# A change to a kernel

A Trainium2 kernel in raw Bass. Each change is traced through the code before it is run; then its result is given, and at the end why.

## The inputs

From the reference program:

~~~python
D_MODEL = 1024
BATCH = 1
SEQ = 256
DEPTH = 2
N_MIXERS = 2
N_ATTN_LAYERS = (DEPTH + 1) // 2
N_CONV_LAYERS = DEPTH // 2
N_HEADS = 8
QK_NOPE_DIM = 128
QK_ROPE_DIM = 64
QK_HEAD_DIM = QK_NOPE_DIM + QK_ROPE_DIM
V_HEAD_DIM = 128
Q_LORA_RANK = 768
KV_LORA_RANK = 256
ROPE_THETA = 10000.0
Q_BLOCK = 128
CONV_WIDTH = 31
CONV_DIM = D_MODEL
N_EXPERTS = 16
N_GROUPS = 4
EXPERTS_PER_GROUP = N_EXPERTS // N_GROUPS
TOP_K = 2
EXPERT_FF = 512
NORM_EPS = 1e-6
kernel_name = 'hybrid_mla_conformer_grouped_moe'
~~~

The reference program's inputs, by name, type and shape:

~~~text
x: float32 [1, 256, 1024]
c: float32 [1, 1024]
positions: int32 [1, 256]
ada_w: float32 [2, 1024, 6144]
ada_b: float32 [2, 6144]
norm1_g: float32 [2, 1024]
norm2_g: float32 [2, 1024]
mla_w_dqkv: float32 [1, 1024, 1088]
mla_q_norm_g: float32 [1, 768]
mla_w_uq: float32 [1, 768, 1536]
mla_kv_norm_g: float32 [1, 256]
mla_w_ukv: float32 [1, 256, 2048]
mla_qk_q_g: float32 [1, 192]
mla_qk_k_g: float32 [1, 192]
mla_w_o: float32 [1, 1024, 1024]
conv_pw1_w: float32 [1, 1024, 2048]
conv_pw1_b: float32 [1, 2048]
conv_dw_w: float32 [1, 31, 1024]
conv_dw_b: float32 [1, 1024]
conv_ln_g: float32 [1, 1024]
conv_ln_b: float32 [1, 1024]
conv_pw2_w: float32 [1, 1024, 1024]
conv_pw2_b: float32 [1, 1024]
router_w: float32 [1024, 16]
router_bias: float32 [16]
moe_w_gate: float32 [2, 16, 1024, 512]
moe_w_up: float32 [2, 16, 1024, 512]
moe_w_down: float32 [2, 16, 512, 1024]
~~~

## The kernel

This version passes the check below. Parts that the changes do not touch are left out, as marked.

~~~python
from contextlib import ExitStack
import concourse.bass as bass
from concourse import mybir
P = 128
D = 1024
T = 256
KD = D // P
NT = T // P
HEADS = 8
PAIRS = HEADS // 2
NOPE = 128
ROPE = 64
# ... lines 13 to 18 left out
TAPS = 31
PADL = TAPS - 1
# ... lines 21 to 31 left out
PIECE = 2048
PBUF = 3
# ... lines 34 to 48 left out
for _name, _n in (("ident", P), ("ones", P), ("before", P), ("causal", 3 * P), ("rot", P), ("iota", SLOTS),
# ... lines 50 to 55 left out
ACT = mybir.ActivationFunctionType
AX = mybir.AxisListType.X
F32 = mybir.dt.float32
I32 = mybir.dt.int32
F32R = mybir.dt.float32r
TWO_PI = 6.283185307179586
PI_A = 6.28125
# ... lines 63 to 72 stand in the diff
def unit_plan():
    def ada(*a):
        return [("ada", i) for i in a]
# ... lines 76 to 82 stand in the diff
    ctx = ExitStack()
    with ctx:
        def sb(name, shape, dt=F32):
            return ctx.enter_context(nc.sbuf_tensor(name, shape, dt))
        def sem(name):
            return ctx.enter_context(nc.semaphore(name))
        PS = ctx.enter_context(nc.psum_tensor("ps", [P, 8, 512], F32))
        ring = [sb(f"ring{s}", [P, SLOT_F]) for s in range(RING)]
        piece_hi = [sb(f"piece_hi{s}", [P, PIECE], F32R) for s in range(PBUF)]
        piece_lo = [sb(f"piece_lo{s}", [P, PIECE], F32R) for s in range(PBUF)]
        RX = sb("acts_split", [P, 2 * KD * T], F32R)
        XT = sb("XT", [P, KD, T])
# ... lines 95 to 98 left out
        mods = sb("mods", [P, 2, 48])
# ... lines 100 to 106 left out
        WORK = sb("work", [P, NWORK])
        def view(at, *shape, of=None):
            n = 1
            for s in shape:
                n *= s
            v = (WORK if of is None else of)[:, at:at + n]
            if len(shape) == 2:
                v = v.rearrange("p (a b) -> p a b", b=shape[1])
            if len(shape) == 3:
# ... lines 116 to 121 stand in the diff
        latT = view(3072, 9, T)
        kn = view(5376, HEADS, T)
        kr = view(3072, PAIRS, T)
        vt = view(7424, NT, HEADS * VD)
        qn = view(9472, HEADS, T)
        qr = view(11520, PAIRS, T)
        sin_t, cos_t = view(12544, T), view(12800, T)
        ropetmp = view(13056, 2, T)
        krope = view(13568, T)
        posi = krope.bitcast(I32)
        kq_rstd = view(13824, 16)
        attn_s = view(0, 2, 3 * P)
        attn_p = view(768, 2, 3 * P)
        attn_pt = view(1536, 2, 3 * P)
        attn_sm = view(2304, 2, 8)
        hgT = view(0, KD, SLOTS + P)
        yT = view(5120, KD, SLOTS + P)
        small = view(5120, 2048)
        wperm = view(7168, NT, SLOTS)
        ysl = view(0, SB, D)
        wpT = view(10240, SB, T)
        sg = view(11264, FF)
        act = view(11776, FF)
        yb = view(12288, D)
        perm = view(0, NT, SLOTS, of=piece_hi[PBUF - 1])
        hch, hcl = view(0, KD, P, of=RX), view(KD * P, KD, P, of=RX)
        aTh, aTl = view(2048, KF, P, of=RX), view(2560, KF, P, of=RX)
        htokh, htokl = view(0, NT, D, of=RX), view(2048, NT, D, of=RX)
        upad = view(2048, KD, PADL + T)
        cacc = view(4352, KD, T)
        sig = view(6400, 4, T)
        diag = view(7424, 2, PE_TAPS, P)
        gate_bias = view(7424 + 2 * PE_TAPS * P, KD)
        hflat = hT[:].rearrange("p k t -> p (k t)")
        def ada_acc(a):
            if a in POOL_ADA:
                return pool_acc[:, POOL_ADA.index(a) % 2, :]
# ... lines 159 to 164 left out
        ident, ones = con_("ident"), con_("ones")
# ... lines 166 to 176 left out
        resid = sem("residual_updated")
        norm_sq, norm_sum, norm_root, norm_scaled, h_ready, xh_ready, xl_ready = sems(
            "norm_sq norm_sum norm_root norm_scaled h_ready xh_ready xl_ready")
# ... lines 180 to 200 left out
        ysl_done, ysl_stored, moe_done = sems("ysl_done ysl_stored moe_done")
# ... lines 202 to 204 left out
        pieces = [[(u, i) for u in units[ph] if u[0] != "ada" for i in range(pieces_of(u))] for ph in (0, 1)]
        def unit_shape(kind, i):
            if kind == "dqkv":
                return (KD, (512, 576)[i])
            return {"ada": (KD, 512), "ukv": (2, 2048), "uq": (KQ, 512), "wo": (KD, 512), "pw1": (KD, 512),
# ... lines 210 to 213 left out
        def unit_source(kind, i):
            if kind == "ada":
                l, j = divmod(i, 12)
                return ada_w[l].rearrange("(k p) n -> p k n", p=P)[:, :, j * 512:(j + 1) * 512]
            w = {"dqkv": w_dqkv, "ukv": w_ukv, "uq": w_uq, "wo": w_o, "pw1": pw1, "pw2": pw2}[kind]
# ... lines 219 to 228 left out
        def piece_bufs(n, k, w):
            return tuple(x[n % PBUF][:, 0:k * w].rearrange("p (k n) -> p k n", n=w) for x in (piece_hi, piece_lo))
        def mixer_piece(mx, n):
            (kind, i), j = pieces[mx][n]
            raw = piece_raw(kind, i, j)
            if raw.shape[2] == ROPE:
                raw = raw.unsqueeze(2).to_broadcast([P, KD, 2, ROPE])
                hi, lo = (x.rearrange("p k (a n) -> p k a n", n=ROPE) for x in piece_bufs(n, KD, P))
            else:
                hi, lo = piece_bufs(n, raw.shape[1], raw.shape[2])
            return raw, hi, lo, (kind, i), j
        def moe_piece(j, i, end=False):
# ... lines 241 to 246 left out
            b = (i if j[0] is None and j[1] == 1 else i + 2) % (2 * PBUF)
            at = (b % 2) * (PIECE // 2)
            hi, lo = (x[b // 2][:, at:at + PIECE // 2].rearrange("p (k n) -> p k n", n=512)
                      for x in (piece_hi, piece_lo))
            return raw, hi, lo
# ... lines 252 to 263 left out
        def after(j, n=1):
# ... lines 265 to 270 left out
        def _(sp):
            def wait_consumed(mx, n):
                ph = 2 * mx
                us = units[mx]
                if us[n][0] == "ada" and us[n][1] in POOL_ADA:
                    sp.wait_ge(pool_used[mx], sum(u[0] == "ada" and u[1] in POOL_ADA for u in us[:n + 1]))
                else:
                    sp.wait_ge(raw_used[mx], sum(not (u[0] == "ada" and u[1] in POOL_ADA) for u in us[:n + 1]))
            def mixer_units(mx):
# ... lines 280 to 282 left out
                for n, (kind, i) in enumerate(units[mx]):
# ... lines 284 to 288 left out
                    if kind == "pw1":
                        src = pw1.rearrange("(k p) (h n) -> h p k n", p=P, h=2)[:, :, :, 256 * i:256 * i + 256]
# ... lines 291 to 295 left out
                    if not mx and n == 0:
                        sp.dma_start(XT[:], xT).then_inc(x_in, 16)
# ... lines 298 to 316 left out
                def step(j, final=False):
                    def expert(j):
                        return sp.value_load(tab[0:1, l, bass.ds(nth(j), 1)] if j[0] is not None else
                                             tab[0:1, l, j[1]:j[1] + 1], min_val=0, max_val=E - 1)
                    if not final:
                        e = expert(after(j))
                    for i in range(3):
                        if (i == 2 and j[0] is None and j[1] == 1) or (i < 2 and final):
                            continue
                        if i == 2:
                            e = expert(j)
                        for half in range(2):
                            sp.wait_ge(lo_ready[2 * l + 1], upto(j, 4 * i + 2 * half + 1))
                            expert_unit(l, e, i, half)
# ... lines 331 to 340 left out
            for k in range(0, KD, 2):
                sp.wait_ge(resid, 3 * KD + k + 2)
                sp.dma_start(out[:, k:k + 2, :], XT[:, k:k + 2, :]).then_inc(stored, 16)
            sp.wait_ge(stored, 16 * (KD // 2))
        def wait_unit(eng, mx, u):
            n = at_of[u]
            per = [2 if v[0] == "pw1" else 1 for v in units[mx]]
# ... lines 348 to 350 left out
        def _(pe):
            mm = nc.tensor.matmul
            tr = nc.tensor.transpose
            def mm3(dst, lhs, rhs, start, stop):
                mm(dst, lhs[0], rhs[0], start=start, stop=False)
                mm(dst, lhs[1], rhs[0], start=False, stop=False)
                return mm(dst, lhs[0], rhs[1], start=False, stop=stop)
            def ada(i):
                a = ADA_ORDER[i]
                if a in POOL_ADA:
                    pe.wait_ge(ada_pooled, POOL_ADA.index(a) + 1)
                else:
                    pe.wait_ge(ada_summed, DVE_ADA.index(a) + 1)
                group = [g for g, (first, _) in enumerate(ADA_GROUPS) if first == i]
                if group and group[0]:
                    pe.wait_ge(ada_stored, group[0])
                for m in range(4):
                    ins = mm(PS[:, 7, 4 * a + m:4 * a + m + 1], ada_acc(a)[:, m * P:(m + 1) * P], ones[:, 0:1],
                             start=True, stop=True)
                ins.then_inc(ada_done, 1)
            def norm_sums(n):
# ... lines 372 to 378 stand in the diff
                n = item[0]
                item[0] += 1
                if n >= 4:
                    pe.wait_ge(item_stored, n - 3)
                return n % 4
            def piece_in(ph, n):
                pe.wait_ge(lo_ready[ph], n + 1)
            def lat():
                for n in range(5):
                    hi, lo = piece_bufs(n, KD, 256 if n < 4 else P)
# ... lines 389 to 393 left out
                    for m in range(2 if n < 4 else 1):
                        for k in range(KD):
# ... lines 396 to 398 left out
                            if n < 4:
                                ins = mm3(PS[:, b, m * T:(m + 1) * T],
                                          (hi[:, k, m * P:(m + 1) * P], lo[:, k, m * P:(m + 1) * P]), x,
                                          k == 0, k == KD - 1)
                            else:
                                ins = mm3(PS[:, 4, 0:T], (hi[:, k, :], lo[:, k, :]), x, k == 0, k == KD - 1)
# ... lines 405 to 408 left out
                for m in range(KQ):
                    mm(PS[:, 5, 0:T], ones, sq[:, m, :], start=(m == 0), stop=(m == KQ - 1))
                for m in range(KKV):
                    ins = mm(PS[:, 5, T:2 * T], ones, sq[:, KQ + m, :], start=(m == 0), stop=(m == KKV - 1))
                ins.then_inc(lat_sum, 1)
                pe.wait_ge(kpe_scaled, 1)
                mm(PS[:, 6, 0:T], con_("rot"), ropetmp[:, 1, :], start=True, stop=True).then_inc(kpe_rot, 1)
            def kv_piece(half):
                n = 5 + half
                _, hi, lo, _, _ = mixer_piece(0, n)
# ... lines 419 to 422 left out
                for pair in range(2):
                    b = item_bank()
                    for a in range(2):
                        c = 256 * (2 * pair + a)
                        for k in range(KKV):
                            ins = mm3(PS[:, b, a * T:(a + 1) * T], (hi[:, k, c:c + NOPE], lo[:, k, c:c + NOPE]),
                                      lat(k, slice(0, T)), k == 0, k == KKV - 1)
                    ins.then_inc(item_done, 1)
                for t in range(NT):
                    b = item_bank()
                    for k in range(KKV):
                        w = [x[:, k, :].rearrange("p (h c) -> p h c", c=256)[:, :, NOPE:] for x in (hi, lo)]
# ... lines 435 to 439 left out
            def q_piece(i):
                n = 7 + i
                _, hi, lo, _, _ = mixer_piece(0, n)
# ... lines 443 to 446 left out
                for a in range(2):
                    for k in range(KQ):
                        ins = mm3(PS[:, b, a * T:(a + 1) * T], (hi[:, k, a * P:(a + 1) * P], lo[:, k, a * P:(a + 1) * P]),
# ... lines 450 to 453 left out
            def k_stats():
                pe.wait_ge(item_stored, 13)
                pe.wait_ge(krope_ready, 1)
                for h in range(HEADS):
                    mm(PS[0:HEADS, 5, 0:T], con_("hsel", HEADS, HEADS * h), sq[:, h, :], start=(h == 0), stop=False)
                mm(PS[0:HEADS, 5, 0:T], con_("kpesel", HEADS), kpe_sq, start=False, stop=True).then_inc(k_sum, 1)
            def k_broadcast():
                pe.wait_ge(k_recip, 1)
                for i in range(PAIRS):
                    if i >= 2:
                        pe.wait_ge(bc_used, i - 1)
                    for a in range(2):
                        row = con_("ident", 1, 2 * i + a, HEADS).to_broadcast([HEADS, P])
                        ins = mm(PS[:, 5 + i % 2, a * T:(a + 1) * T], row, rstd[0:HEADS, 0:T], start=True, stop=True)
                    ins.then_inc(bc_done, 1)
            def q_stats():
                pe.wait_ge(item_stored, 19)
                pe.wait_ge(bc_used, PAIRS)
                for h in range(HEADS):
                    mm(PS[0:HEADS, 5, 0:T], con_("hsel", HEADS, HEADS * h), sq[:, h, :], start=(h == 0), stop=False)
                for g in range(PAIRS):
                    ins = mm(PS[0:HEADS, 5, 0:T], con_("psel", HEADS, HEADS * g), sq_rope[:, g, :], start=False,
                             stop=(g == PAIRS - 1))
                ins.then_inc(q_sum, 1)
                for i in range(2):
                    for a in range(2):
                        ins = mm(PS[:, i, a * T:(a + 1) * T], con_("rot"), qr[:, 2 * i + a, :], start=True, stop=True)
# ... lines 481 to 486 left out
            def attn_scores(h):
# ... lines 488 to 494 left out
                for qb, at, n in ((0, 0, P), (1, P, 2 * P)):
                    q = slice(qb * P, (qb + 1) * P)
                    mm(b[:, at:at + n], qn[:, h, q], kn[:, h, 0:n], start=True, stop=False)
                    ins = mm(b[:, at:at + n], qr[r, g, q], kr[r, g, 0:n], start=False, stop=True)
                ins.then_inc(s_done, 1)
            def attn_values(h):
# ... lines 501 to 513 left out
                mm(b[:, 0:T], vt[:, 0, h * VD:(h + 1) * VD], pt[:, 0:T], start=True, stop=False)
                mm(b[:, P:T], vt[:, 1, h * VD:(h + 1) * VD], pt[:, T:T + P], start=False,
                   stop=True).then_inc(o_done, 1)
            def project(mx, first, free):
                for i in range(4):
                    if mx == 0 and i:
                        ada(13 + i)
                    _, hi, lo, _, _ = mixer_piece(mx, first + i)
                    piece_in(2 * mx, first + i)
                    for m in range(2):
                        for k in range(KD):
                            if i == 0 and m == 0:
                                free(k)
                            ins = mm3(PS[:, i, m * T:(m + 1) * T],
                                      (hi[:, k, m * P:(m + 1) * P], lo[:, k, m * P:(m + 1) * P]),
# ... lines 529 to 532 left out
            def mixer0():
# ... lines 534 to 536 left out
                for a in range(4):
                    ada(a)
                lat()
                kv_piece(0)
                ada(4)
                kv_piece(1)
                ada(5)
                k_stats()
                for i in range(6):
# ... lines 546 to 548 left out
                    if i:
                        ada(5 + i)
                q_stats()
                for h in range(HEADS):
# ... lines 553 to 555 left out
                    if h in (2, 5):
                        ada(11 + h // 3)
                attn_values(HEADS - 1)
                ada(13)
                project(0, 13, lambda k: pe.wait_ge(ol_ready, k + 1))
            def conv(c):
                pe.wait_ge(diag_ready, c + 1)
                pe.wait_ge(glu_ready, c + 1)
                if c >= 2:
                    pe.wait_ge(conv_ready, c // 2 * 2)
                for j in range(PE_TAPS):
                    ins = mm(PS[:, 5 + c % 2, 0:T], diag[:, c % 2, j, :], upad[:, c, j:j + T], start=(j == 0),
                             stop=(j == PE_TAPS - 1))
                ins.then_inc(conv_pe, 1)
            def mixer1():
                norm_sums(2)
                for n in range(8):
                    i, half = divmod(n, 2)
                    _, hi, lo, _, _ = mixer_piece(1, n)
# ... lines 575 to 578 left out
                    for m in range(2):
                        for k in range(KD):
                            if n == 0 and m == 0:
                                pe.wait_ge(xl_ready, 4 + k // 2 + 1)
                            ins = mm3(PS[:, b, m * T:(m + 1) * T],
                                      (hi[:, k, m * P:(m + 1) * P], lo[:, k, m * P:(m + 1) * P]),
                                      (xh[:, k, :], xl[:, k, :]), k == 0, k == KD - 1)
# ... lines 586 to 601 stand in the diff
                ins.then_inc(ln_sum, 1)
                for k in range(KD):
# ... lines 604 to 609 stand in the diff
                if l == 0:
                    ada(17)
                norm_sums(n)
                if l == 0:
                    ada(18)
                for t in range(NT):
                    for k in range(KD):
                        if t == 0:
                            pe.wait_ge(h_ready, 8 * n + k + 1)
                        ins = mm(PS[:, 0, t * E:(t + 1) * E], hT[:, k, t * P:(t + 1) * P],
# ... lines 620 to 632 left out
                mm(b[:, 0:E], con_("before"), picks[0], start=True, stop=True)
                mm(b[:, E:2 * E], con_("before"), picks[1], start=True, stop=False)
                mm(b[:, E:2 * E], ones, picks[0], start=False, stop=True)
                for t in range(NT):
                    ins = mm(b[0:E, 64:64 + P], picks[t], ones, start=(t == 0), stop=(t == NT - 1))
# ... lines 638 to 641 left out
                mm(b[:, 0:E], c16, con_("tri16", E, 0, E), start=True, stop=True)
                mm(b[0:E, 64:65], con_("tri16", E, 0, E), c16[:, 0:1], start=True, stop=True)
                mm(b[0:E, 65:66], con_("tri16", E, 0, E), n16, start=True, stop=True).then_inc(offs_done, 1)
                pe.wait_ge(slots_ready, l + 1)
                mm(PS[0:1, 3, 0:NTAB], ones[0:E, 0:1], small[0:E, 1024:1024 + NTAB], start=True,
# ... lines 647 to 649 left out
                for k in range(KD):
# ... lines 651 to 655 left out
                    for t in range(NT):
                        mm(PS[:, banks[k % 4], :], htokh[:, t, c], perm[:, t, :], start=(t == 0), stop=False)
                        ins = mm(PS[:, banks[k % 4], :], htokl[:, t, c], perm[:, t, :], start=False,
# ... lines 659 to 678 left out
                def gate_up(j, first, second=False):
# ... lines 680 to 682 left out
                    for i in range(8):
# ... lines 684 to 686 left out
                        if i == 6 and not (first or second):
                            y_turn(after(j, -2))
                        _, hi, lo = moe_piece(j, i)
                        pe.wait_ge(lo_ready[ph], upto(j, i))
                        for k in range(2):
                            kk = 2 * q + k
                            ins = mm3(PS[:, u, :], (hch[:, kk, :], hcl[:, kk, :]), (hi[:, k, :], lo[:, k, :]),
# ... lines 694 to 700 left out
                def down(j, of, end=False):
                    for i in range(4):
                        half, q = divmod(i, 2)
                        p = i if end else i + 8
                        _, hi, lo = moe_piece(j, p, end)
# ... lines 706 to 708 left out
                        for k in (2 * q, 2 * q + 1):
                            ins = mm3(PS[:, 3 + half, :], (aTh[:, k, :], aTl[:, k, :]), (hi[:, k % 2, :], lo[:, k % 2, :]),
# ... lines 711 to 736 left out
                for k in range(KD):
                    for s in range(SB):
                        ins = mm(PS[:, k // 2, (k % 2) * T:(k % 2 + 1) * T], ysl[:, s, k * P:(k + 1) * P],
                                 wpT[:, s, :], start=(s == 0), stop=(s == SB - 1))
                    if k % 2:
                        ins.then_inc(moe_done, 1)
            mixer0()
            moe(0)
            mixer1()
            moe(1)
        @block.scalar
        def _(act_e):
            A = nc.scalar.activation
            act_e.wait_ge(eps_ready, 2)
# ... lines 751 to 764 stand in the diff
                act_e.wait_ge(mods_ready, n + 1)
                for k in range(KD):
                    if k % 2 == 0 and n % 2 == 0 and k:
                        split_pair(hT, h_ready, KD * n, k // 2 - 1)
                    act_e.wait_ge(norm_scaled, 4 * n + k // 2 + 1)
                    A(hT[:, k, :], hT[:, k, :], ACT.Identity, bias=mods[:, l, 24 * w + k:24 * w + k + 1],
                      scale=gsc[:, n, k:k + 1]).then_inc(h_ready, 1)
                if n % 2 == 0:
                    split_pair(hT, h_ready, KD * n, 3)
            def split_pair(src, done, base, i):
                act_e.wait_ge(done, base + 2 * i + 2)
                A(xh[:, 2 * i:2 * i + 2, :], src[:, 2 * i:2 * i + 2, :], ACT.Copy).then_inc(xh_ready, 1)
            def hi(mx, n):
                raw, h, _, u, _ = mixer_piece(mx, n)
                wait_unit(act_e, mx, u)
                if n >= PBUF:
                    act_e.wait_ge(piece_used[2 * mx], n - PBUF + 1)
                elif mx:
                    act_e.wait_ge(piece_used[1], upto((inner_blocks(act_e, 0), 4), 3))
                A(h, raw, ACT.Copy).then_inc(hi_ready[2 * mx], 1)
            def root_of(dst, src, n):
                return A(dst, src, ACT.Sqrt, bias=eps[0:dst.shape[0], 0:1], scale=1.0 / n)
            def two(b):
                return PS[:, b, :].rearrange("p (a t) -> p a t", t=T)
            def store_lat(n):
                act_e.wait_ge(item_done, n + 1)
                if n < 4:
                    A(latT[:, 2 * n:2 * n + 2, :], two(n), ACT.Copy)
                    A(sq[:, 2 * n:2 * n + 2, :], two(n), ACT.Square).then_inc(item_stored, 1)
                else:
                    A(latT[:, 8, :], PS[:, 4, 0:T], ACT.Copy)
                    A(kpe_sq, PS[:, 4, 0:T], ACT.Square).then_inc(item_stored, 1)
            def store_k(n, pair):
# ... lines 798 to 801 left out
                A(kn[:, ks, :], two(n % 4), ACT.Identity, scale=vcol("gk_nope"))
                A(sq[:, ks, :], two(n % 4), ACT.Square).then_inc(item_stored, 1)
            def store_v(n, t, half):
                act_e.wait_ge(item_done, n + 1)
                A(vt[:, t, half * 512:(half + 1) * 512], PS[:, n % 4, :], ACT.Copy).then_inc(item_stored, 1)
            def store_q(i):
                n = 13 + i
                act_e.wait_ge(item_done, n + 1)
                if i == 0:
                    act_e.wait_ge(k_sum, 1)
                g = i % 4
                dst, s, gain = ((qn[:, 2 * g:2 * g + 2, :], sq[:, 2 * g:2 * g + 2, :], "gq_nope") if i < 4 else
                                (qr[:, 2 * g:2 * g + 2, :], sq_rope[:, 2 * g:2 * g + 2, :], "gq_rope"))
                A(dst, two(n % 4), ACT.Identity, scale=vcol(gain))
# ... lines 816 to 823 stand in the diff
                        hi(0, n + 3)
                act_e.wait_ge(lat_sum, 1)
                root_of(root[:, 0:T], PS[:, 5, 0:T], QR).then_inc(lat_root, 1)
                root_of(root[:, T:2 * T], PS[:, 5, T:2 * T], KVR).then_inc(lat_root, 1)
                act_e.wait_ge(angles, 2)
                A(sin_t, sin_t, ACT.Sin).then_inc(tables, 1)
                A(cos_t, cos_t, ACT.Sin, bias=eps[:, 1:2], scale=-1.0).then_inc(tables, 1)
                for i in (3, 0, 1, 2):
                    act_e.wait_ge(lat_ready, {3: 1, 0: 2, 1: 3, 2: 4}[i])
                    A(xh[:, 2 * i:2 * i + 2, :], latT[:, 2 * i:2 * i + 2, :], ACT.Copy).then_inc(lath_ready, 1)
                hi(0, 7)
                n = 5
                for half in range(2):
# ... lines 837 to 842 left out
                    if half == 0:
                        hi(0, 8)
                act_e.wait_ge(k_sum, 1)
                root_of(root[0:HEADS, 0:T], PS[0:HEADS, 5, 0:T], QK).then_inc(k_root, 1)
                hi(0, 9)
                for i in range(6):
                    if i < 3:
                        hi(0, 10 + i)
# ... lines 851 to 854 left out
                for h in range(HEADS):
# ... lines 856 to 859 left out
                    for i, (at, n) in enumerate(((0, P), (P, 2 * P))):
                        A(attn_p[:, h % 2, at:at + n], attn_s[:, h % 2, at:at + n], ACT.Exp,
                          bias=sm[:, 2 + i:3 + i], accum_out=sm[:, 4 + i:5 + i]).then_inc(p_exp, 1)
                    act_e.wait_ge(pt_done, h + 1)
                    if h >= 2:
                        act_e.wait_ge(o_done, h - 1)
                    A(attn_pt[:, h % 2, :], PS[:, 2 + h % 2, 0:3 * P], ACT.Copy).then_inc(pt_stored, 1)
                    act_e.wait_ge(o_done, h + 1)
                    A(xh[:, h, :], PS[:, 5 + h % 2, 0:T], ACT.Copy).then_inc(oh_ready, 1)
                for n in range(13, 17):
# ... lines 870 to 881 stand in the diff
                        if c >= 4:
# ... lines 883 to 888 stand in the diff
                    act_e.wait_ge(ln_centred, i + 1)
                    A(sq[:, 2 * i:2 * i + 2, :], cacc[:, 2 * i:2 * i + 2, :], ACT.Square).then_inc(ln_sq, 1)
                act_e.wait_ge(ln_var, 1)
                A(root[:, 0:T], PS[:, 5, 0:T], ACT.Sqrt, bias=eps[:, 0:1], scale=1.0 / D).then_inc(ln_root, 1)
                for k in range(KD):
                    act_e.wait_ge(ln_scaled, k // 2 + 1)
                    A(cacc[:, k, :], cacc[:, k, :], ACT.Silu, bias=vcol("ln_b", k),
# ... lines 896 to 903 stand in the diff
                act_e.wait_ge(logits_done, l + 1)
                A(small[:, 0:2 * E], PS[:, 0, 0:2 * E], ACT.Sigmoid).then_inc(scores_ready, 1)
                for i in range(4):
                    t, half = divmod(i, 2)
                    act_e.wait_ge(htok_done, 4 * l + i + 1)
                    A(htokh[:, t, half * 512:(half + 1) * 512], PS[:, 5 + i % 2, :],
                      ACT.Copy).then_inc(htokh_ready, 1)
                def hi_m(j, i, end=False):
# ... lines 912 to 915 left out
                    if j[0] is None and j[1] == 1 and i < 2 * PBUF:
                        if i == 0:
                            act_e.wait_ge(piece_used[2 * l], len(pieces[l]))
                    else:
                        act_e.wait_ge(piece_used[ph], upto(j, i, 2 * PBUF))
                    A(h, raw, ACT.Copy).then_inc(hi_ready[ph], 1)
                for i in range(4):
                    hi_m((None, 1), i)
                for k in range(KD):
                    act_e.wait_ge(gather_done, 8 * l + k + 1)
                    A(hgT[:, k, 0:SLOTS], PS[:, (5, 6, 4, 0)[k % 4], :], ACT.Copy).then_inc(gather_stored, 1)
                act_e.wait_ge(table_ready, l + 1)
                inner = inner_blocks(act_e, l)
                def slot_in(j):
                    s0 = block_slot(act_e, l, j)
                    A(hch, hgT[:, :, bass.ds(s0, P)], ACT.Copy).then_inc(hch_ready[l], 1)
                def y_out(j):
                    act_e.wait_ge(ytt_done[l], nth(j, 2, -1))
                    s0 = block_slot(act_e, l, j)
                    A(yT[:, 0:4, bass.ds(s0, P)], PS[:, 5, :].rearrange("p (m c) -> p m c", c=P),
                      ACT.Copy).then_inc(yta_stored[l], 1)
                def act_high(j):
                    act_e.wait_ge(att_done[l], nth(j))
                    for half in range(2):
                        A(aTh[:, 2 * half:2 * half + 2, :],
                          PS[:, 2, 256 * half:256 * half + 256].rearrange("p (m c) -> p m c", c=P),
                          ACT.Copy).then_inc(ath_ready[l], 1)
                def y_store(j, half, piece):
                    act_e.wait_ge(piece_used[ph], piece)
                    A(yb[:, 512 * half:512 * half + 512], PS[:, 3 + half, :], ACT.Copy).then_inc(y_stored[l], 1)
                def silu(j):
                    act_e.wait_ge(piece_used[ph], upto(j, 3))
                    A(sg, PS[:, 0, :], ACT.Silu).then_inc(silu_done[l], 1)
# ... lines 949 to 951 left out
                def step(j, second=False, last=False):
                    hi_m(j, 4)
                    hi_m(j, 5)
                    act_high(after(j, -1))
                    hi_m(j, 6)
                    hi_m(j, 7)
                    if not second:
                        act_e.wait_ge(act_ready[l], nth(j, 1, -1))
                    silu(j)
                    hi_m(j, 8)
                    hi_m(j, 9)
                    if not second:
                        y_out(after(j, -2))
                    hi_m(j, 10)
                    hi_m(j, 11)
                    if not last:
                        act_e.wait_ge(piece_used[ph], upto(j, 7))
                        slot_in(after(j))
                    ahead(j, 0, last)
                    y_store(after(j, -1), 0, upto(j, 9))
                    ahead(j, 2, last)
                    y_store(after(j, -1), 1, upto(j, 11))
# ... lines 974 to 985 left out
                step((None, 2), second=True)
# ... lines 987 to 995 left out
                for i in range(8):
                    s, half = divmod(i, 2)
                    act_e.wait_ge(ysl_done, 8 * l + i + 1)
                    A(ysl[:, s, half * 512:(half + 1) * 512], PS[:, 5 + i % 2, :],
# ... lines 1000 to 1005 left out
        def _(pool):
# ... lines 1007 to 1009 left out
            def step(ins):
                seq[0] += 1
                ins.then_inc(pool_seq, 1)
                pool.wait_ge(pool_seq, seq[0])
            def ada(mx, a):
                wait_unit(pool, mx, ("ada", a))
                n = POOL_ADA.index(a)
                if n >= 2:
                    pool.wait_ge(ada_done, ADA_ORDER.index(POOL_ADA[n - 2]) + 1)
                w = unit_ap("ada", a)
                acc, tmp = ada_acc(a), pool_acc[:, 2, :]
                step(nc.gpsimd.tensor_scalar(acc, w[:, 0, :], sc[:, 0:1], 1.0, ALU.mult, ALU.mult))
                for k in range(1, KD):
                    step(nc.gpsimd.tensor_scalar(tmp, w[:, k, :], sc[:, k:k + 1], 1.0, ALU.mult, ALU.mult))
                    if k < KD - 1:
                        step(nc.gpsimd.tensor_tensor(acc, acc, tmp, ALU.add))
                nc.gpsimd.tensor_tensor(acc, acc, tmp, ALU.add).then_inc(ada_pooled, 1)
                pool.wait_ge(ada_pooled, n + 1)
                pool.sem_inc(pool_used[mx], 1)
            pool.wait_ge(silu_c, 1)
            for a in POOL_ADA:
                if a < ADA_MIXER1:
                    ada(0, a)
            pool.wait_ge(con_in, 16)
            pool.wait_ge(resid, 2 * KD)
            for c in range(KD):
                if c >= 2:
                    pool.wait_ge(conv_pe, c - 1)
                for j in range(PE_TAPS):
# ... lines 1039 to 1047 stand in the diff
            seq = [0]
            def tick(ins):
                seq[0] += 1
                ins.then_inc(dve_seq, 1)
            def step(ins):
                tick(ins)
                dve.wait_ge(dve_seq, seq[0])
            def bc(ap, shape):
                return ap.to_broadcast(shape)
            def ada_sum(mx, a):
                wait_unit(dve, mx, ("ada", a))
                if a == 0:
                    dve.wait_ge(silu_c, 1)
                n = DVE_ADA.index(a)
                if n >= 2 and a != 5:
                    dve.wait_ge(ada_done, ADA_ORDER.index(DVE_ADA[n - 2]) + 1)
                w, acc = unit_ap("ada", a), ada_acc(a)
                step(v.tensor_scalar(acc, w[:, 0, :], sc[:, 0:1], None, ALU.mult))
                for k in range(1, KD):
                    ins = v.scalar_tensor_tensor(out=acc, in0=w[:, k, :], scalar=sc[:, k:k + 1], in1=acc,
                                                 op0=ALU.mult, op1=ALU.add)
                    if k < KD - 1:
                        step(ins)
                ins.then_inc(ada_summed, 1)
                dve.wait_ge(ada_summed, n + 1)
                dve.sem_inc(raw_used[mx], 1)
            def ada_store(g):
                a, b = ADA_GROUPS[g]
                dve.wait_ge(ada_done, b)
                v.tensor_tensor(mods[:].rearrange("p l c -> p (l c)")[:, 4 * a:4 * b], PS[:, 7, 4 * a:4 * b],
                                vcol("ada_b", 4 * a, 4 * (b - a)), ALU.add).then_inc(ada_stored, 1)
                dve.wait_ge(ada_stored, g + 1)
            def mods_for(n):
                l, w = divmod(n, 2)
                v.scalar_tensor_tensor(out=gsc[:, n, :], in0=mods[:, l, 24 * w + 8:24 * w + 16], scalar=1.0,
                                       in1=vcol(("norm1", "norm2")[w], KD * l, KD), op0=ALU.add,
                                       op1=ALU.mult).then_inc(mods_ready, 1)
            def norm(n):
                dve.wait_ge(norm_root, n + 1)
                step(v.reciprocal(rstd[:, 0:T], root[:, 0:T]))
                for i in range(4):
                    ks = slice(2 * i, 2 * i + 2)
                    v.tensor_tensor(hT[:, ks, :], XT[:, ks, :], bc(rstd[:, 0:T].unsqueeze(1), [P, 2, T]),
# ... lines 1091 to 1097 left out
            def lo(mx, n):
                raw, h, l_, u, j = mixer_piece(mx, n)
                dve.wait_ge(hi_ready[2 * mx], n + 1)
                v.tensor_tensor(l_, raw, h.bitcast(F32), ALU.subtract).then_inc(lo_ready[2 * mx], 1)
                if j == pieces_of(u) - 1:
                    dve.wait_ge(lo_ready[2 * mx], n + 1)
                    dve.sem_inc(raw_used[mx], 1)
            def residual(bank, k, gate):
                at = (k % 2) * T
                return v.scalar_tensor_tensor(out=XT[:, k, :], in0=PS[:, bank, at:at + T], scalar=gate,
                                              in1=XT[:, k, :], op0=ALU.mult, op1=ALU.add)
# ... lines 1109 to 1188 left out
                v.tensor_tensor(xl[:, h, :], PS[:, 5 + h % 2, 0:T], xh[:, h, :].bitcast(F32),
                                ALU.subtract).then_inc(ol_ready, 1)
            def mixer0():
                ada_sum(0, 0)
                ada_sum(0, 1)
                norm(0)
                ada_sum(0, 2)
# ... lines 1196 to 1206 stand in the diff
                    lo(0, n)
                latents()
                ada_sum(0, 7)
                for n in range(7, 9):
                    lo(0, n)
                dve.wait_ge(k_root, 1)
                dve.wait_ge(lat_ready, 4)
                v.reciprocal(rstd[0:HEADS, 0:T], root[0:HEADS, 0:T]).then_inc(k_recip, 1)
                scale_keys()
                for n in range(9, 11):
                    lo(0, n)
                ada_sum(0, 9)
                for n in range(11, 13):
                    lo(0, n)
                ada_sum(0, 11)
                dve.wait_ge(bc_used, PAIRS)
                queries()
                for h in range(HEADS):
# ... lines 1225 to 1228 left out
                    if h == 3:
                        ada_sum(0, 13)
                    if h == 4:
                        ada_store(1)
                        mods_for(1)
                o_low(HEADS - 1)
                for n in range(13, 15):
                    lo(0, n)
                ada_sum(0, 15)
                for n in range(15, 17):
                    lo(0, n)
                ada_sum(0, 17)
                for k in range(KD):
                    dve.wait_ge(proj_done[0], k // 2 + 1)
                    residual(k // 2, k, mods[:, 0, 16 + k:17 + k]).then_inc(resid, 1)
            def conv_pair(i):
                cs = (2 * i, 2 * i + 1)
                for c in cs:
                    a = c % 2
                    dve.wait_ge(glu_sig, c + 1)
                    v.scalar_tensor_tensor(out=upad[:, c, PADL:], in0=PS[:, (2 * i) % 4, a * T:(a + 1) * T],
                                           scalar=vcol("pw1_b", c), in1=sig[:, c % 4, :], op0=ALU.add,
                                           op1=ALU.mult).then_inc(glu_ready, 1)
                dve.wait_ge(glu_ready, cs[1] + 1)
                for c in cs:
                    j = PE_TAPS
                    tick(v.tensor_scalar(cacc[:, c, :], upad[:, c, j:j + T], vcol("dw_w", c * TAPS + j),
                                         vcol("dw_b", c), ALU.mult, ALU.add))
                for j in range(PE_TAPS + 1, TAPS):
                    for c in cs:
                        dve.wait_ge(dve_seq, seq[0] - 1)
                        tick(v.scalar_tensor_tensor(out=cacc[:, c, :], in0=upad[:, c, j:j + T],
                                                    scalar=vcol("dw_w", c * TAPS + j), in1=cacc[:, c, :],
                                                    op0=ALU.mult, op1=ALU.add))
                dve.wait_ge(dve_seq, seq[0])
                for c in cs:
                    dve.wait_ge(conv_pe, c + 1)
# ... lines 1266 to 1290 stand in the diff
                    ks = slice(2 * i, 2 * i + 2)
                    v.tensor_tensor(cacc[:, ks, :], cacc[:, ks, :], bc(rstd[:, T:2 * T].unsqueeze(1), [P, 2, T]),
                                    ALU.subtract).then_inc(ln_centred, 1)
                for k in range(KD):
                    tick(v.tensor_scalar(XT[:, k, :], XT[:, k, :], gate_bias[:, k:k + 1], None, ALU.add))
                dve.wait_ge(ln_root, 1)
                step(v.reciprocal(rstd[:, 0:T], root[:, 0:T]))
                for i in range(4):
                    ks = slice(2 * i, 2 * i + 2)
# ... lines 1300 to 1307 stand in the diff
            def route(l):
                def buf(at, *shape):
                    n = 1
                    for s_ in shape:
                        n *= s_
                    b = small[:, at:at + n]
                    return b if len(shape) == 1 else b.rearrange("p (a b) -> p a b", b=shape[1])
# ... lines 1315 to 1406 left out
            def moe(l):
# ... lines 1408 to 1449 left out
                def moe_step(j, second=False, last=False):
# ... lines 1451 to 1455 left out
                    if not second:
# ... lines 1457 to 1476 left out
                lo_m(after(one), 3)
                moe_step((None, 2), second=True)
                with dve.Fori(0, inner) as r:
                    moe_step((r, 3))
                final = (inner, 3)
                moe_step(final, last=True)
# ... lines 1483 to 1489 stand in the diff
            moe(0)
            mixer1()
            moe(1)
def kernel(**inputs):
    import numpy as np
    import concourse.bacc as bacc
# ... lines 1496 to 1501 left out
    half = ROPE // 2
# ... lines 1503 to 1530 left out
    con = np.concatenate([
        np.eye(P), np.ones((P, P)), i[:, None] < i[None, :],
# ... lines 1533 to 1537 left out
    arrays = {
# ... lines 1539 to 1548 left out
        "pw1": f["conv_pw1_w"][0],
# ... lines 1550 to 1565 left out
~~~

## The check

Each version is built for the chip and then run in the instruction-level simulator with its race detector on. The run must end, and the outputs must be finite and agree with the reference within bounds. A version can fail by a data race, a semaphore race, a deadlock, NaN or inf, wrong values, a read of memory that it has not written, or a refusal by the build. The simulator fills memory that was never written with NaN and refuses most reads of bytes that still belong to an earlier tile. The race detector takes semaphore waits and drains, with what follows from them, as order. Queue order serves between TensorE's matmuls and transposes, except in the row-tile case below; on another engine it does not order a compute instruction's write after an earlier compute instruction's read, whatever the distance. It also counts as data races, when nothing orders them, two engines on one PSUM bank and 32-partition quadrant, reads included; two matmuls from different row tiles of one tiling mode into one bank and quadrant; and two Pool instructions in which different Q7 cores both read or both write the same 16 partitions, the cores being counted from each operand's start partition. A wait on an engine's compute instruction covers its earlier compute instructions. Most reads of SBUF or PSUM bytes last written under another tensor's name are refused, padding included.

## Change 1, to the kernel above

~~~diff
--- before.py
+++ after.py
@@ -63,10 +63,10 @@
 PI_B = 0.0019350051879882812
 PI_C = TWO_PI - PI_A - PI_B
 MAGIC = 12582912.0
-POOL_ADA = [4, 6, 8, 10, 12, 14, 16, 18, 21, 23]
+POOL_ADA = [4, 6, 8, 10, 12, 14, 16, 18, 19, 20, 22]
 DVE_ADA = [a for a in range(24) if a not in POOL_ADA]
 ADA_GROUPS = ((0, 4), (4, 12), (12, 19), (19, 24))
-ADA_ORDER = (0, 1, 2, 3, 5, 4, 7, 6, 9, 8, 11, 10, 13, 12, 15, 14, 17, 16, 18, 19, 20, 22, 21, 23)
+ADA_ORDER = (0, 1, 2, 3, 5, 4, 7, 6, 9, 8, 11, 10, 13, 12, 15, 14, 17, 16, 18, 19, 20, 21, 22, 23)
 ADA_MIXER1 = 19
 def pieces_of(u):
     return 3 if u == ("dqkv", 1) else 2
@@ -76,7 +76,7 @@
     first = ada(0, 1, 2, 3) + [("dqkv", 0)] + ada(4, 5) + [("dqkv", 1), ("ukv", 0)] + ada(6, 7) + [("uq", 0)]
     first += ada(8) + [("uq", 1)] + ada(9) + [("uq", 2)] + ada(10, 11, 12, 13) + [("wo", 0)] + ada(14, 15)
     first += [("wo", 1)] + ada(16, 17, 18)
-    second = [("pw1", 0)] + ada(19) + [("pw1", 1)] + ada(20) + [("pw1", 2)] + ada(21) + [("pw1", 3)] + ada(22, 23)
+    second = [("pw1", 0), ("pw1", 1)] + ada(19) + [("pw1", 2)] + ada(20) + [("pw1", 3)] + ada(21, 22, 23)
     second += [("pw2", 0), ("pw2", 1)]
     return first, second
 def build(nc, xT, vec, con, rbias, pos, ada_w, w_dqkv, w_uq, w_ukv, w_o, pw1, pw2, w_gate, w_up, w_down, out):
@@ -116,6 +116,8 @@
                 v = v.rearrange("p (a b c) -> p a b c", b=shape[1], c=shape[2])
             return v
         xh, xl = view(0, KD, T, of=RX), view(KD * T, KD, T, of=RX)
+        def norm_squares(n):
+            return view(6400 if n == 2 else 0, KD, T)
         sq = view(0, KD, T)
         sq_rope = view(2048, PAIRS, T)
         kpe_sq = view(2048, T)
@@ -372,7 +374,7 @@
                 for i in range(4):
                     pe.wait_ge(norm_sq, 4 * n + i + 1)
                     for k in (2 * i, 2 * i + 1):
-                        ins = mm(PS[:, 4, 0:T], ones, sq[:, k, :], start=(k == 0), stop=(k == KD - 1))
+                        ins = mm(PS[:, 4, 0:T], ones, norm_squares(n)[:, k, :], start=(k == 0), stop=(k == KD - 1))
                 ins.then_inc(norm_sum, 1)
             item = [0]
             def item_bank():
@@ -586,16 +588,16 @@
                     ins.then_inc(glu_done, 1)
                     pe.wait_ge(glu_done, n + 1)
                     pe.sem_inc(piece_used[2], 1)
-                    if half and i:
+                    if half and i in (1, 2):
                         conv(2 * i - 2)
                         conv(2 * i - 1)
-                        if i < 3:
-                            ada(18 + i)
+                        if i == 2:
+                            ada(19)
+                conv(4)
+                conv(5)
+                ada(20)
                 conv(6)
                 conv(7)
-                ada(21)
-                ada(22)
-                ada(23)
                 for k in range(KD):
                     pe.wait_ge(conv_ready, k + 1)
                     ins = mm(PS[:, 4, 0:T], ones, cacc[:, k, :], start=(k == 0), stop=(k == KD - 1))
@@ -604,6 +606,8 @@
                     pe.wait_ge(ln_sq, k // 2 + 1)
                     ins = mm(PS[:, 5, 0:T], ones, sq[:, k, :], start=(k == 0), stop=(k == KD - 1))
                 ins.then_inc(ln_var, 1)
+                for i in (21, 22, 23):
+                    ada(i)
                 project(1, 8, lambda k: pe.wait_ge(xl_ready, 8 + k // 2 + 1))
             def moe(l):
                 ph, n = 2 * l + 1, 2 * l + 1
@@ -751,14 +755,18 @@
             act_e.wait_ge(vec_in, 16)
             A(sc[:], vcol("c", 0, KD), ACT.Silu).then_inc(silu_c, 1)
             def norm(n):
+                if n == 2:
+                    for i in range(PBUF):
+                        hi(1, i)
                 for i in range(4):
                     if n == 0:
                         act_e.wait_ge(x_in, 16)
                     else:
                         act_e.wait_ge(resid, KD * (n - 1) + 2 * i + 2)
-                    if n == 2 and i == 0:
-                        act_e.wait_ge(moe_done, 4)
-                    A(sq[:, 2 * i:2 * i + 2, :], XT[:, 2 * i:2 * i + 2, :], ACT.Square).then_inc(norm_sq, 1)
+                    A(norm_squares(n)[:, 2 * i:2 * i + 2, :], XT[:, 2 * i:2 * i + 2, :], ACT.Square).then_inc(norm_sq, 1)
+                if n == 0:
+                    hi(0, 0)
+                    hi(0, 1)
                 act_e.wait_ge(norm_sum, n + 1)
                 A(root[:, 0:T], PS[:, 4, 0:T], ACT.Sqrt, bias=eps[:, 0:1], scale=1.0 / D).then_inc(norm_root, 1)
                 l, w = divmod(n, 2)
@@ -816,8 +824,7 @@
                 A(s, two(n % 4), ACT.Square).then_inc(item_stored, 1)
             def mixer0():
                 norm(0)
-                for n in range(3):
-                    hi(0, n)
+                hi(0, 2)
                 for n in range(5):
                     store_lat(n)
                     if n < 4:
@@ -870,12 +877,12 @@
                     hi(0, n)
             def mixer1():
                 norm(2)
-                for n in range(3):
-                    hi(1, n)
+                hi(1, 3)
                 for i in range(4):
-                    for n in (2 * i + 3, 2 * i + 4):
-                        if n < 8:
-                            hi(1, n)
+                    if i:
+                        for n in (2 * i + 2, 2 * i + 3):
+                            if n < 8:
+                                hi(1, n)
                     act_e.wait_ge(glu_done, 2 * i + 2)
                     for a in range(2):
                         c = 2 * i + a
@@ -883,6 +890,8 @@
                             act_e.wait_ge(glu_ready, c - 3)
                         A(sig[:, c % 4, :], PS[:, (2 * i + 1) % 4, a * T:(a + 1) * T], ACT.Sigmoid,
                           bias=vcol("pw1_b", KD + c)).then_inc(glu_sig, 1)
+                for n in range(8, 11):
+                    hi(1, n)
                 act_e.wait_ge(ln_sum, 1)
                 A(rstd[:, T:2 * T], PS[:, 4, 0:T], ACT.Copy, scale=1.0 / D).then_inc(ln_mean, 1)
                 for i in range(4):
@@ -896,8 +905,7 @@
                       scale=vcol("ln_g", k)).then_inc(ln_silu, 1)
                     if k % 2:
                         split_pair(cacc, ln_silu, 0, k // 2)
-                for n in range(8, 12):
-                    hi(1, n)
+                hi(1, 11)
             def moe(l):
                 ph = 2 * l + 1
                 norm(ph)
@@ -1039,9 +1047,8 @@
                     ins = nc.gpsimd.tensor_scalar(diag[:, c % 2, j, :], ident, vcol("dw_w", c * TAPS + j), 1.0,
                                                   ALU.mult, ALU.mult)
                 ins.then_inc(diag_ready, 1)
-            for a in POOL_ADA:
-                if a >= ADA_MIXER1:
-                    ada(1, a)
+                if c in (1, 3, 5):
+                    ada(1, (19, 20, 22)[c // 2])
         @block.vector
         def _(dve):
             v = nc.vector
@@ -1196,11 +1203,11 @@
                 ada_sum(0, 3)
                 ada_store(0)
                 mods_for(0)
+                lo(0, 0)
                 split_x(hT, xh_ready, 0, xl_ready)
                 dve.wait_ge(con_in, 16)
                 dve.wait_ge(rb_in, 16)
-                for n in range(2):
-                    lo(0, n)
+                lo(0, 1)
                 rope_tables()
                 ada_sum(0, 5)
                 for n in range(2, 7):
@@ -1266,25 +1273,27 @@
                     v.tensor_tensor(cacc[:, c, :], cacc[:, c, :], PS[:, 5 + c % 2, 0:T],
                                     ALU.add).then_inc(conv_ready, 1)
             def mixer1():
-                step(v.memset(upad[:, :, 0:PADL], 0.0))
+                for n in range(PBUF):
+                    lo(1, n)
                 ada_store(2)
                 mods_for(2)
+                for k in range(KD):
+                    dve.wait_ge(moe_done, k // 2 + 1)
+                    residual(k // 2, k, mods[:, 0, 40 + k:41 + k]).then_inc(resid, 1)
+                step(v.memset(upad[:, :, 0:PADL], 0.0))
                 norm(2)
                 split_x(hT, xh_ready, 4, xl_ready)
-                for n in range(3):
+                lo(1, 3)
+                for i in range(4):
+                    if i in (1, 2):
+                        lo(1, 2 * i + 2)
+                        lo(1, 2 * i + 3)
+                    if i == 3:
+                        ada_sum(1, 21)
+                    conv_pair(i)
+                ada_sum(1, 23)
+                for n in range(8, 11):
                     lo(1, n)
-                ada_sum(1, 19)
-                for n in range(3, 5):
-                    lo(1, n)
-                ada_sum(1, 20)
-                for i in range(4):
-                    for n in (2 * i + 5, 2 * i + 6):
-                        if n < 8:
-                            lo(1, n)
-                    conv_pair(i)
-                ada_sum(1, 22)
-                ada_store(3)
-                mods_for(3)
                 step(v.tensor_tensor(gate_bias, mods[:, 1, 16:24], vcol("pw2_b", 0, KD), ALU.mult))
                 dve.wait_ge(ln_mean, 1)
                 for i in range(4):
@@ -1300,8 +1309,9 @@
                     v.tensor_tensor(cacc[:, ks, :], cacc[:, ks, :], bc(rstd[:, 0:T].unsqueeze(1), [P, 2, T]),
                                     ALU.mult).then_inc(ln_scaled, 1)
                 split_x(cacc, xh_ready, 8, xl_ready)
-                for n in range(8, 12):
-                    lo(1, n)
+                lo(1, 11)
+                ada_store(3)
+                mods_for(3)
                 for k in range(KD):
                     dve.wait_ge(proj_done[1], k // 2 + 1)
                     residual(k // 2, k, mods[:, 1, 16 + k:17 + k]).then_inc(resid, 1)
@@ -1483,7 +1493,7 @@
                 act_low(final)
                 y_out(after(final, -1))
                 y_out(final)
-                for k in range(KD):
+                for k in range(KD if l else 0):
                     dve.wait_ge(moe_done, 4 * l + k // 2 + 1)
                     residual(k // 2, k, mods[:, l, 40 + k:41 + k]).then_inc(resid, 1)
             mixer0()
~~~

### Trace

1. Diff in order.
 - `POOL_ADA`/`ADA_ORDER`: units 19, 20, 22 go to Pool, 21 and 23 to DVE.
 - `unit_plan`: ("pw1", 1) now precedes ada 19.
 - `norm_squares(n)`: new view of WORK, at 6400 for n == 2, else 0. PE and ACT both use it.
 - PE mixer1: conv(4), conv(5), ada(20), conv(6), conv(7); ada 21 to 23 move after `ln_var`.
 - ACT norm: hi(1,0..2) come before the squares, the `moe_done` wait is dropped, and hi(0,0), hi(0,1) move ahead of `norm_sum`. Later hi calls are reordered.
 - Pool: ada 19, 20, 22 are done inside the diag loop after c = 1, 3, 5.
 - DVE: the lo calls are reordered, the layer 0 MoE residual moves into mixer1, and `ada_store(3)` moves to after lo(1,11).

2. Ada bookkeeping. DVE_ADA is 0,1,2,3,5,7,9,11,13,15,17,21,23.
 - Pool ada(19) has n = 8 and waits for POOL_ADA[6] = 16, order index 17, so `ada_done` >= 18. PE reaches that in moe(0).
 - Pool ada(20) has n = 9 and waits for 18, so 19.
 - Pool ada(22) has n = 10 and waits for 19, so 20, which PE ada(19) gives after conv(3).
 - DVE 21 (n = 11) waits for 15, and DVE 23 (n = 12) waits for 17. Both come early.
 - PE order 19, 20, 21, 22, 23 matches ADA_ORDER. ada(19) waits for `ada_stored` >= 3, and DVE does `ada_store(2)` at the head of mixer1. The counts agree.

3. Can mixer1 lock up?
 - PE runs pieces 0 to 3, conv(0), conv(1), pieces 4 and 5, conv(2), conv(3), ada(19), pieces 6 and 7, conv(4).
 - DVE supplies lo 0 to 3 before conv_pair(0), lo 4, 5 before conv_pair(1), and lo 6, 7 before conv_pair(2).
 - ACT hi(1,3) needs `piece_used` >= 1, hi 4 and 5 need 2 and 3, hi 6 and 7 need 4 and 5. Value 5 follows piece 4, which comes after conv(1), and that is covered by conv_pair(0).
 - conv(4) waits `conv_ready` >= 4, from conv_pair(1).
 - Pool's c = 6 follows ada(22), which needs `ada_done` 20, already met before conv(4). No cycle appears among the printed waits.

4. norm(0): ACT's hi(0,0) now stands before `norm_root`, while DVE does ada_sum(0,2) and ada_sum(0,3) only after norm(0).
 - dqkv 0 is unit 4. With a ring of three slots it needs unit 1 consumed, and DVE does that before norm(0). With two slots it would need unit 2, and a cycle would close.
 - The value of RING is left out, so no fault is taken from this.

5. Moved residual: `dve.wait_ge(moe_done, k // 2 + 1)` for k = 0..7 uses values 1 to 4, and `resid` rises from 8 to 16. ACT norm(2) waits 10, 12, 14, 16. The lo calls ahead of it write only piece buffers.
 - ACT's removed `moe_done` 4 wait guarded the old squares at 0..2048 against PE's reads of `ysl` at 0. The new squares start at 6400, and `wpT` starts at 10240.
 - `yT` is view(5120, KD, SLOTS + P). Its reads feed `ysl`, which the MoE sums whose `moe_done` leads to `resid` have already taken in. That side of the removal holds.
 - The upad memset at 2048..4336 comes after all four `moe_done` values, so `ysl` has been read.

6. What else lies in the new square area? `view(6400, KD, T)` is 8 x 256 = 2048 columns, so WORK columns 6400 to 8448.
 - `sig = view(6400, 4, T)` covers 6400..7424. ACT writes it after `glu_done`, which follows PE's norm sum in queue order, so it is ordered.
 - `cacc` is 4352..6400 and ends exactly where the squares begin.
 - `diag = view(7424, 2, PE_TAPS, P)` starts at 7424. Squares k = 4, 5 occupy 7424..7936, and k = 6, 7 occupy 7936..8448. Whatever PE_TAPS is, provided it is at least one, diag[:, 0, 0, :] at 7424..7552 shares columns with square k = 4.

7. What holds Pool back from writing diag while squares live there? Before the loop Pool has `pool.wait_ge(con_in, 16)` and `pool.wait_ge(resid, 2 * KD)`, that is `resid` >= 16. For c = 0 and c = 1 the test `if c >= 2` adds nothing, and the first instruction writes diag[:, 0, 0, :]. Its earlier layer 0 ada waits do not involve norm(2).
 - `resid` 16 comes from DVE's residual for k = 7. Before it DVE waited for `moe_done` and its lo pieces, never for `norm_sq` or `norm_sum` of norm 2.
 - ACT writes squares 4, 5 after `resid` >= 14 and raises `norm_sq`. No wait carries that increment to Pool.
 - ACT writes squares 6, 7 after `resid` >= 16, the very value that releases Pool.
 - PE reads square k = 4 after `norm_sq` >= 8 + 3 = 11, and Pool has no wait on that read either.

8. Could an indirect path order them? For Pool's write to follow PE's read, DVE's k = 7 residual would have to follow `norm_sum` 3. It cannot: the last `norm_sq` needs `resid` >= 16 first, and PE raises `norm_sum` only after all four squares. The k = 7 residual therefore always precedes the end of the norm sum.
 - The engines have independent instruction streams and are ordered only by semaphores, as the Trainium skill's architecture overview states. Pool's diag write and ACT's write of square 4 are unordered, as are Pool's write and PE's read.
 - Before the change the squares of norm 2 were `sq` at 0..2048, clear of diag, so `resid` >= 16 was enough there.

9. The remaining moves.
 - `gate_bias` needs mods[:, 1, 16:24], units 16 and 17, in group 2, already stored.
 - mods_for(3) follows `ada_store(3)`, which waits for `ada_done` 24. PE reaches that before project(1), and no DVE step beyond that point gates it.
 - PSUM bank 7 is written by PE ada 19 to 23 and read by `ada_store(3)` only after 24. `ada_store(2)` is covered by `ada_stored` 3.

10. Weighing: deadlock in norm(0) rests on an unseen ring size and looks unlikely. The overlap of norm 2's squares with diag is unordered on every schedule, for a write against a write (ACT, Pool) and a write against a read (Pool, PE). Corrupted norm sums or conv weights could follow as wrong values, but the race detector should meet the pair first. The forecast is a data race on WORK columns from 7424.

Verdict before the run: it fails with a data race (chance of passing: 3 in 100).

### Result

The version failed with a data race.

~~~text
RaceCondition: Single-core race (core 0)
WRITE(work) without proper synchronization with prior op READ(work) which is PE instruction #2398, but this WRITE is only synchronized with PE instructions through #2393.
Prior Instruction I-2213 :  PE Matmult wait:S[norm_sq]>=11 out=[dt.float32@ps_set+2048:[[4096, 128], [1, 256]]] in=[dt.float32@work_set+7424:[[13840, 128], [1, 256]], dt.float32@consts_set+128:[[1568, 128], [1, 128]]] start_tensor_calc=False stop_tensor_calc=False tile_size=(128, 128) tile_position=(0, 0) 
Current Instruction I-5235 :  PL TensorScalarPtr wait:S[residual_updated]>=16 out=[dt.float32@work_set+7424:[[13840, 128], [1, 128]]] in=[dt.float32@consts_set:[[1568, 128], [1, 128]], dt.float32@vecs_set+197:[[573, 128], [1, 1]], 1] op0=AluOpType.mult reverse0=False op1=AluOpType.mult reverse1=False apply_transpose=False is_tensor_scalar_addr=False is_scalar_tensor_tensor=False is_tensor_tensor_scan=False negate_second_output=False 
~~~

## Trying a fix

Steps 6 to 8 found it: I-2213 is PE's read of square 4 at `norm_sq` >= 11, and I-5235 is Pool's write of `diag` at column 7424, released by `resid` >= 16. Pool must wait for `norm_sum` 3; moving the squares would need unseen free columns.

~~~diff
--- before.py
+++ after.py
@@ -1041,4 +1041,5 @@
             pool.wait_ge(con_in, 16)
             pool.wait_ge(resid, 2 * KD)
+            pool.wait_ge(norm_sum, 3)
             for c in range(KD):
                 if c >= 2:
~~~

`norm_sum` rises once per norm, so 3 marks the end of PE's sum for norm 2, which waited for all of ACT's squares. Both pairs are then ordered. PE needs no `diag` slice and no Pool unit of mixer 1 before that sum, so no cycle should close. The remaining risk is a second fault among the reordered pieces and ring units, some of whose lines are left out; the printed waits show none. Chance of passing: 86 in 100.

The patched version passed the check.

The pass confirms that the added wait closes the race; the patched version was not run on a chip. It cures the fault and gives up the overlap of Pool's first diagonals with norm 2's sum. "Pool must wait" and "unseen free columns" are false: the printed views show another place, columns 5120 to 7168, clear of `upad` and `diag`, with `cacc` and `sig` written only later.

## Why change 1 failed

The deciding rule is that engines are ordered only by semaphores, from the Trainium skill's architecture overview. Before the change the same Pool wait sufficed, because norm 2's squares lay at 0 to 2048, clear of `diag`.

A chip is exposed too: Pool may overwrite a square before PE reads it, or ACT may overwrite a diagonal already built. Neither harm was run.

The trace in hindsight. The forecast was right. Steps 6 to 8 decided it: the column overlap, Pool's sole gate, and the proof that the norm sum ends after the value that opens it. The message confirms the PE and Pool pair; the ACT and Pool pair of step 7 is likewise unordered in the code but is not named.

Step 4's doubt rested on the unprinted RING; the patched version keeps the same order in norm(0), so its pass settles that no such cycle closes in the simulator. It also passes with the reordered convs and ada units of step 3 and the dropped `moe_done` wait of step 5.

To carry over. When a scratch view is moved inside a shared buffer, compute its column range against every other view there, and for each overlap ask whether every write of the view used later, on each engine that writes it, is ordered after every use of the view used earlier, by waits or drains, with what follows from them, or, between TensorE's matmuls and transposes, by queue order (the row-tile case apart). A wait for the value that merely starts the producer of the earlier view does not give that order.
